# A change to a kernel

A Trainium2 kernel in Tile. Each change is traced through the code before it is run; then its result is given, and at the end why.

## The inputs

From the reference program:

~~~python
D_MODEL = 1024
BATCH = 1
SEQ = 256
DEPTH = 2
D_MIX = 2 * D_MODEL
SSD_WIDTH = D_MIX // 2
SSD_HEAD_DIM = 64
SSD_HEADS = SSD_WIDTH // SSD_HEAD_DIM
SSD_GROUPS = 2
SSD_STATE = 64
SSD_CONV = 4
SSD_CHUNK = 128
D_XBC = SSD_WIDTH + 2 * SSD_GROUPS * SSD_STATE
D_SSD_IN = SSD_WIDTH + D_XBC + SSD_HEADS
MLSTM_WIDTH = D_MIX // 4
MLSTM_HEAD_DIM = 128
MLSTM_HEADS = MLSTM_WIDTH // MLSTM_HEAD_DIM
MLSTM_CONV = 4
MLSTM_CHUNK = 128
D_MLSTM_IN = 2 * MLSTM_WIDTH + 2 * MLSTM_HEADS
RWKV_WIDTH = D_MIX // 4
RWKV_HEAD_DIM = 64
RWKV_HEADS = RWKV_WIDTH // RWKV_HEAD_DIM
RWKV_DECAY_RANK = 64
RWKV_AAA_RANK = 64
RWKV_GATE_RANK = 128
D_RWKV_IN = 3 * RWKV_WIDTH + RWKV_DECAY_RANK + RWKV_AAA_RANK + RWKV_GATE_RANK
D_IN = D_SSD_IN + D_MLSTM_IN + D_RWKV_IN
D_FF = 2816
FFN_HALF = 0.5
EPS = 1e-6
RWKV_GN_EPS = 64e-5
_first_inputs = first_inputs
_narrow_inputs = first_inputs
DEPTH_2 = 1
ATTN_WIDTH = D_MODEL // 2
CONV_WIDTH = D_MODEL - ATTN_WIDTH
HEAD_DIM = 64
CONV_K = 3
def setup_inputs(seed=0):
    out = dict(first_inputs(seed))
    for name, value in second_inputs(seed + 1).items():
        if name != "x":
            out[name + "_2"] = value
    return out
def setup_inputs(seed=0):
    import zlib
    import numpy as np
    out = dict(_drawn_inputs(seed))
    spreads = {}
    factors = {}
    for name, (base, spread) in spreads.items():
        noise = np.random.default_rng([zlib.crc32(name.encode()), seed]).standard_normal(out[name].shape)
        drawn = base * np.exp(spread * noise) if base else spread * noise
        out[name] = jnp.asarray(drawn.astype(out[name].dtype))
    for name, factor in factors.items():
        out[name] = (out[name] * factor).astype(out[name].dtype)
    return out
~~~

## The kernel

This version passes the check below. Parts that the changes do not touch are left out, as marked.

~~~python
import math
import re
from contextlib import ExitStack
import concourse.bass as bass
import concourse.tile as tile
from concourse import mybir
F32 = mybir.dt.float32
F32R = mybir.dt.float32r
I32 = mybir.dt.int32
AF = mybir.ActivationFunctionType
OP = mybir.AluOpType
AX = mybir.AxisListType
PSUM = bass.MemoryType.PSUM
T = 256
D = 1024
DT = D // 128
FF = 2816
FT = FF // 128
LAYERS = 2
EPS = 1e-6
GN_EPS = 64e-5
DECAY = math.exp(-0.5)
NEG = -1e30
RING = 40
WARM = 3
DENSE = 0.3
W_OUT = ((("rwkv0", "rwkv1"), (12, 13, 14, 15)), (("ssd",), (0, 1, 2, 3, 4, 5, 6, 7)), (("mlstm",), (8, 9, 10, 11)))
IN_TILES = (["wa", "gl"] + [f"{n}{j}" for n in "krv" for j in (0, 1)] + ["dtg"]
            + [f"{n}{j}" for n in "krv" for j in (2, 3)] + [f"xb{i}" for i in (8, 9, 0, 1, 2, 3, 4, 5, 6, 7)]
            + [f"z{i}" for i in range(8)] + [f"xm{i}" for i in range(4)] + [f"o{i}" for i in range(4)])
IN_INDEX = {n: i for i, n in enumerate(IN_TILES)}
N_BLOCKS = LAYERS * (2 * (2 * FT * DT + FT * DT) + len(IN_TILES) * DT + 16 * DT) \
    + (24 * DT + DT * DT + 2 * FT * DT + FT * DT)
N_CHUNKS = N_BLOCKS // 8
PARAMS = []
for _l in range(LAYERS):
    PARAMS += [(f"ffn1_norm{_l}", 8), (f"mix_norm{_l}", 8), (f"ffn2_norm{_l}", 8),
               (f"xb_w{_l}", 40), (f"xb_b{_l}", 10), (f"ssd_d{_l}", 8), (f"ssd_norm{_l}", 8),
               (f"xm_w{_l}", 16), (f"xm_b{_l}", 4), (f"mlstm_norm{_l}", 4), (f"dtg_b{_l}", 1),
               (f"a_log{_l}", 1), (f"mu{_l}", 14), (f"w0{_l}", 4), (f"a0{_l}", 4), (f"k_k{_l}", 4),
               (f"k_a{_l}", 4), (f"r_k{_l}", 4), (f"ln_w{_l}", 4), (f"ln_b{_l}", 4)]
PARAMS += [("final_norm", 8), ("c", 8), ("b_ada", 48), ("g_mix", 8), ("conv_w", 12), ("conv_b", 4),
           ("g_mixed", 8), ("g_ffn", 8), ("up_w", 132), ("up_b", 44), ("g_final", 8)]
PCOL = {}
_n = 0
for _name, _c in PARAMS:
    PCOL[_name] = _n
    _n += _c
N_PCOLS = _n
CONSTS = [("ident", 128), ("causal", 128), ("notcausal", 128), ("amask", 256), ("half16", 2), ("low16", 2), ("ident16", 256),
          ("seg64", 256), ("seg128", 256), ("segneg", 256), ("half", 2), ("blk2", 128), ("sign", 1)]
CCOL = {}
_n = 0
for _name, _c in CONSTS:
    CCOL[_name] = _n
    _n += _c
N_CCOLS = _n
def _program(tc, a, order, dbg=None):
    nc = tc.nc
    es = ExitStack()
    dbg = dbg or (lambda name, ap: None)
    V, S, G, PE = nc.vector, nc.scalar, nc.gpsimd, nc.tensor
    def pool(name, bufs=1, **kw):
        return es.enter_context(tc.tile_pool(name=name, bufs=bufs, **kw))
    const = pool("const")
    wp = pool("weights")
    act = pool("act")
    ps = pool("psum", 1, space=PSUM)
    dram = pool("dram", 1, space=bass.MemoryType.DRAM)
    x = const.tile([128, DT, T], F32, name="x")
    par = const.tile([128, N_PCOLS], F32, name="par")
    cst = const.tile([128, N_CCOLS], F32, name="cst")
    nc.sync.dma_start(par, a["par"])
    ones = const.tile([128, 1], F32, name="ones")
    V.memset(ones, 1.0)
    mhalf = const.tile([128, 1], F32, name="mhalf")
    V.memset(mhalf, -0.5)
    warm = act.tile([128, 512], F32, name="tmp", bufs=2)
    V.memset(warm, 0.0)
    p = ps.tile([128, 512], F32, name="st")
    for _ in range(WARM):
        PE.matmul(p, warm[:, 0:128], warm, start=True, stop=True)
    def P(name, j=0, n=1):
        c = PCOL[name] + j
        return par[:, c:c + n]
    def C(name, j=0, n=None):
        c = CCOL[name] + j
        return cst[:, c:c + (dict(CONSTS)[name] - j if n is None else n)]
    ident = C("ident")
    chunks = {}
    def chunk(ci):
        if ci in chunks or ci >= N_CHUNKS:
            return
        raw = wp.tile([128, 1024], F32, name="raw", bufs=3)
        nc.sync.dma_start(raw, a["ws"][ci])
        hi = wp.tile([128, 1024], F32R, name="whi", bufs=3)
        lo = wp.tile([128, 1024], F32R, name="wlo", bufs=3)
        S.copy(hi, raw)
        V.tensor_sub(lo, raw, hi.bitcast(F32))
        chunks[ci] = (hi, lo)
    def block(mat, l, k, m):
        i = len(order)
        order.append((mat, l, k, m))
        ci, b = divmod(i, 8)
        for c in range(ci, ci + 3):
            chunk(c)
        hi, lo = chunks[ci]
        if b == 7:
            del chunks[ci - 1 if ci - 1 in chunks else ci]
        return hi[:, b * 128:b * 128 + 128], lo[:, b * 128:b * 128 + 128]
    def mm(p, blk, xh, xl, start, stop):
        h, lo = block(*blk)
        PE.matmul(p, h, xh, start=start, stop=False, skip_group_check=True)
        PE.matmul(p, h, xl, start=False, stop=False, skip_group_check=True)
        PE.matmul(p, lo, xh, start=False, stop=stop, skip_group_check=True)
    def bank():
        return ps.tile([128, 2, T], F32, name="d", bufs=3)
    def dense(p, mat, l, m, K, xs, k0=0):
        for k in range(K):
            mm(p, (mat, l, k0 + k, m), xs[0][:, k], xs[1][:, k], k == 0, k == K - 1)
    def dense2(mat, l, ms, K, xs):
        p = bank()
        for i, m in enumerate(ms):
            dense(p[:, i], mat, l, m, K, xs)
        return p
    def group(mat, l, ms, K, xs, lead):
        pp = [bank(), bank()]
        def step(i, m, k):
            mm(pp[i // 2][:, i % 2], (mat, l, k, m), xs[0][:, k], xs[1][:, k], k == 0 and i % 2 == 0, k == K - 1)
        for i, m in enumerate(ms):
            for k in range(lead):
                step(i, m, k)
        for k in range(lead, K):
            for i, m in enumerate(ms):
                step(i, m, k)
        return pp
    def split(src, hi, lo):
        S.copy(hi, src)
        V.tensor_sub(lo, src, hi.bitcast(F32))
    def mps(shape=(128, 512), tag="m"):
        return ps.tile(list(shape), F32, name=tag, bufs=4 if tag == "m" else 1)
    def rsqrt(dst, m, n):
        G.tensor_tensor(dst, m, mhalf.to_broadcast([128, n]), op=OP.pow)
    def stat_rstd(accs, width, eps, chain=False):
# ... lines 145 to 151 left out
        m = act.tile([128, 2, 4], F32, name="stm", bufs=2)
        def root(c0, c1):
            rsqrt(m[:, 1, c0:c1], m[:, 0, c0:c1], c1 - c0)
        if chain:
# ... lines 156 to 162 left out
            V.tensor_mul(m[:, 1, 2:4], m[:, 1, 2:4], r)
        else:
            V.tensor_scalar(m[:, 0, :2 * n], p[:, :2 * n], 1.0 / width, eps, op0=OP.mult, op1=OP.add)
            root(0, 2 * n)
        out = []
        p2 = mps(tag="st")
        for i in range(n):
# ... lines 170 to 173 left out
            rb = act.tile([128, T], F32, name="rb", bufs=2)
# ... lines 175 to 177 left out
    def big(dtype=F32R):
        return act.tile([128, DT, T], dtype, name="big", bufs=4)
    def pair():
        return big(), big()
    def tmp():
        return act.tile([128, 2, T], F32, name="tmp", bufs=2)
    def new_acc():
        return act.tile([128, 2, T], F32, name="acc", bufs=2)
    def add_square(acc, js, src, gain=None):
        u = js[0] % 2
        a = acc[:, u:u + len(js)]
        sq = a if js[0] < 2 else tmp()[:, :len(js)]
        if gain:
            for i, j in enumerate(js):
                S.activation(sq[:, i], src[:, i], AF.Square, scale=P(gain, j))
        else:
            S.activation(sq, src, AF.Square)
        if js[0] >= 2:
            V.tensor_add(a, a, sq)
    OUTS = ((0, 1), (2, 3), (4, 5), (6,), (7,))
    def cut(t, js):
        return t[:, js[0]:js[-1] + 1]
    def gained(js, xg, gain):
        for j in js:
            S.activation(xg[0][:, j], x[:, j], AF.Copy, scale=P(gain, j))
        for j in js:
            V.scalar_tensor_tensor(xg[1][:, j], x[:, j], P(gain, j), xg[0][:, j].bitcast(F32),
                                   op0=OP.mult, op1=OP.subtract)
    def prep(js, acc, xg=None, gain=None):
        add_square(acc, js, cut(x, js))
        if gain:
            gained(js, xg, gain)
    def normalize(rb, gain):
        xn = pair()
        for j in range(0, DT, 2):
            n = tmp()
            for i in (j, j + 1):
                V.scalar_tensor_tensor(n[:, i - j], x[:, i], P(gain, i), rb, op0=OP.mult, op1=OP.mult)
            split(n, xn[0][:, j:j + 2], xn[1][:, j:j + 2])
        return xn
    def ffn(l, which, acc, xg, next_gain):
        with tc.tile_pool(name=f"ffn{which}{l}", bufs=1) as fp:
            gu, dn = f"ffn{which}_w_gate_up", f"ffn{which}_w_down"
            rb, = stat_rstd([acc], D, EPS)
            xn = normalize(rb, f"ffn{which}_norm{l}")
            hh = fp.tile([128, FT, T], F32R, name="hh")
            hl = fp.tile([128, FT, T], F32R, name="hl")
            for t in range(FT):
                if t in (0, 2):
                    pp = group(gu, l, (t, FT + t, t + 1, FT + t + 1), DT, xn if t else xg, 2 if t else 6)
                p = pp[t % 2] if t < 4 else dense2(gu, l, (t, FT + t), DT, xn)
                s = fp.tile([128, T], F32, name="s", bufs=2)
                h = fp.tile([128, T], F32, name="h", bufs=2)
                if t < 2:
                    g2 = fp.tile([128, T], F32, name="g2", bufs=2)
                    V.tensor_mul(g2, p[:, 0], rb)
                    S.activation(s, g2, AF.Silu)
                    V.tensor_mul(s, s, rb)
                else:
                    S.activation(s, p[:, 0], AF.Silu)
                V.tensor_mul(h, s, p[:, 1])
                split(h, hh[:, t], hl[:, t])
                if (l, which) == (LAYERS - 1, 2):
                    if t < 16:
                        ada_load(t)
                        ada(t)
                    else:
                        ada_load(t)
            if (l, which) == (LAYERS - 1, 2):
# ... lines 247 to 249 left out
            acc = new_acc()
            xg = new_acc() if last else pair()
            for js in OUTS:
                p = dense2(dn, l, js, FT, (hh, hl))[:, :len(js)]
                V.scalar_tensor_tensor(cut(x, js), p, 0.5, cut(x, js), op0=OP.mult, op1=OP.add)
                if last:
                    add_square(acc, js, cut(x, js))
                    add_square(xg, js, cut(x, js), "final_norm")
                else:
                    prep(js, acc, xg, next_gain)
        return acc, xg
    def conv_silu(p, raw, dst, w, b, js, taps):
        for i, j in enumerate(js):
            S.activation(dst[:, i], p[:, i], AF.Identity, bias=P(b, j), scale=P(w, j * taps + taps - 1))
        S.copy(raw, p)
        for i, j in enumerate(js):
            for k in range(taps - 2, -1, -1):
                d = taps - 1 - k
                V.scalar_tensor_tensor(dst[:, i, d:], raw[:, i, :T - d], P(w, j * taps + k), dst[:, i, d:],
                                       op0=OP.mult, op1=OP.add)
        S.activation(dst, dst, AF.Silu)
    def bc(ap, shape):
        return ap.to_broadcast(shape)
    def mixers(l, acc, xg):
        mx = ExitStack()
        mp = mx.enter_context(tc.tile_pool(name=f"mix{l}", bufs=1))
        def ring(*shape, dtype=F32):
            return mp.tile(list(shape), dtype, name="w2", bufs=RING)
        def weight(i):
            w = ring(128, 512)
            nc.sync.dma_start(w, a["small"][l, i])
            return w
        nka = mp.tile([128, 4], F32, name="nka")
        V.tensor_scalar(nka, P(f"k_a{l}", 0, 4), -1.0, None, op0=OP.mult)
        omm = mp.tile([128, 14], F32, name="omm")
        V.tensor_scalar(omm, P(f"mu{l}", 0, 14), -1.0, 1.0, op0=OP.mult, op1=OP.add)
        def shifted(src, dst, j):
            for i in range(2):
                S.activation(dst[:, i], src[:, i], AF.Copy, scale=omm[:, j + i:j + i + 1])
            raw = src
            if src.space == PSUM:
                raw = ring(128, 2, T)
                S.copy(raw, src)
            for i in range(2):
                V.scalar_tensor_tensor(dst[:, i, 1:], raw[:, i, :T - 1], P(f"mu{l}", j + i), dst[:, i, 1:],
                                       op0=OP.mult, op1=OP.add)
        def scaled(p):
            n = ring(128, 2, T)
            V.tensor_mul(n, p, bc(rb.unsqueeze(1), [128, 2, T]))
            return n
        rb, = stat_rstd([acc], D, EPS)
        xn = normalize(rb, f"mix_norm{l}")
        wagl = mp.tile([128, 2, T], F32, name="wagl")
        b = {"wagl": wagl, "wup": weight(0), "gup": weight(1), "nka": nka}
        pre = {}
        p, pre["k0"] = group("w_in", l, (0, 1, 2, 3), DT, xg, 6)
        shifted(scaled(p), wagl, 12)
        S.activation(wagl[0:64, 0], wagl[0:64, 0], AF.Tanh)
        S.activation(wagl[:, 1], wagl[:, 1], AF.Sigmoid)
        def w_in(name):
            kind, i = re.match(r"([a-z]+)(\d*)", name).groups()
            m = IN_INDEX[name]
            if kind == "dtg":
                p = bank()[:, 0]
                dense(p, "w_in", l, m, DT, xn)
                b["dg"] = ring(128, 2, T)[:, 0]
                S.activation(b["dg"], p, AF.Identity, bias=P(f"dtg_b{l}"))
                return
            i = int(i)
            js = (i, i + 1)
            if name == "r0":
                pre["r0"], pre["v0"] = group("w_in", l, (m, m + 1, m + 2, m + 3), DT, xn, 2)
            p = pre[name] if name in pre else dense2("w_in", l, (m, m + 1), DT, xn)
            if name == "k0":
                p = scaled(p)
            if kind in ("r", "k", "v"):
                b[name] = ring(128, 2, T)
                shifted(p, b[name], {"r": 0, "k": 4, "v": 8}[kind] + i)
            elif kind == "xm":
                b["xm", i // 2], b["xc", i // 2] = ring(128, 2, T), ring(128, 2, T)
                conv_silu(p, b["xm", i // 2], b["xc", i // 2], f"xm_w{l}", f"xm_b{l}", js, 4)
            elif kind == "o":
                b["so", i // 2] = ring(128, 2, T)
                S.activation(b["so", i // 2], p, AF.Sigmoid)
            elif kind == "z":
                if i == 0:
                    b["sz"] = big(F32)
                S.activation(b["sz"][:, i:i + 2], p, AF.Silu)
            else:
                if i == 8:
                    b["xs"] = big(F32)
                    b["bcT"] = ring(128, 2, T)
                dst = cut(b["xs"], js) if i < 8 else b["bcT"]
                conv_silu(p, ring(128, 2, T), dst, f"xb_w{l}", f"xb_b{l}", js, 4)
        nxt = []
        def w_out(js, ks, last):
            p = bank()[:, :len(js)]
            for u, j in enumerate(js):
                for i, k in enumerate(ks):
                    hi, lo = b["y", k]
                    mm(p[:, u], ("w_out", l, k, j), hi, lo, i == 0, i == len(ks) - 1)
            V.tensor_add(cut(x, js), cut(x, js), p)
            if last:
                if js[0] == 0:
                    nxt.extend((new_acc(), pair()))
                prep(js, *nxt, f"ffn2_norm{l}")
        work = [(n, (), DENSE * (8 if n == "dtg" else 16), lambda n=n: w_in(n)) for n in IN_TILES[2:]
                if n == "dtg" or int(n[-1]) % 2 == 0]
        for i, (need, ks) in enumerate(W_OUT):
            last = i == len(W_OUT) - 1
            for js in OUTS if last else ((0, 1), (2, 3), (4, 5), (6, 7)):
                work.append((None, need, DENSE * len(ks) * len(js), lambda js=js, ks=ks, last=last: w_out(js, ks, last)))
        weave(work, [rwkv(l, 0, mp, ring, b), rwkv(l, 1, mp, ring, b), gates(l, mp, ring, b),
                     ssd(l, mp, ring, b), mlstm(l, mp, ring, weight, b)])
        mx.close()
        return nxt
    def weave(work, gens):
        done, now = {}, 0.0
        chains = [[0.0, g, None] for g in gens]
        work = list(work)
        while work or chains:
            free = [c for c in chains if c[2] is None or c[2] in done]
            c = min(free, key=lambda c: max(c[0], done.get(c[2], 0.0))) if free else None
            if c:
                c[0] = max(c[0], done.get(c[2], 0.0))
            ready = work and all(n in done for n in work[0][1])
            if c and (not ready or c[0] <= now):
                c[2] = None
                try:
                    r = next(c[1])
                except StopIteration as e:
                    chains.remove(c)
                    done[e.value] = c[0]
                    continue
                if isinstance(r, str):
                    c[2] = r
                else:
                    c[0] += r
            else:
                name, need, cost, fn = work.pop(0)
                now = max([now] + [done[n] for n in need])
                fn()
                now += cost
                if name:
                    done[name] = now
    def rwkv(l, hf, mp, ring, b):
        hp = (2 * hf, 2 * hf + 1)
        wagl, wu, gu = b["wagl"], b["wup"], b["gup"]
        if hf:
            yield "v0"
        def two(name):
            return P(f"{name}{l}", 2 * hf, 2)
        sg, aa = ring(128, 2, T), ring(128, 2, T)
        pd, pa = mps(), mps()
        for j, h in enumerate(hp):
            PE.matmul(pd[:, j * T:(j + 1) * T], wu[0:64, h * 128:(h + 1) * 128], wagl[0:64, 0], start=True, stop=True)
            PE.matmul(pa[:, j * T:(j + 1) * T], wu[64:128, h * 128:(h + 1) * 128], wagl[64:128, 0], start=True, stop=True)
        for j, h in enumerate(hp):
            S.activation(sg[:, j], pd[:, j * T:(j + 1) * T], AF.Sigmoid, bias=P(f"w0{l}", h))
            S.activation(aa[:, j], pa[:, j * T:(j + 1) * T], AF.Sigmoid, bias=P(f"a0{l}", h))
        yield 2.0
        lc, pin = ring(128, 2, T), ring(128, 2, T)
        for j in range(2):
            V.tensor_tensor_scan(lc[:, j], C("seg64"), sg[:, j], 0.0, op0=OP.mult, op1=OP.add)
        V.tensor_sub(sg, lc, sg)
        pinv, pex = lc, sg
        S.activation(pin, lc, AF.Exp, scale=-DECAY)
        S.activation(pinv, lc, AF.Exp, scale=DECAY)
        S.activation(pex, sg, AF.Exp, scale=-DECAY)
        pc = mp.tile([128, 2, 4], F32, name="pc", bufs=2)
        V.tensor_copy(pc, pin[:, :, 63:T:64])
        yield 4.0
        yield f"k{2 * hf}"
        k2 = b[f"k{2 * hf}"]
        kk, sq = ring(128, 2, T), ring(128, 2, T)
        V.tensor_mul(kk, k2, bc(two("k_k").unsqueeze(2), [128, 2, T]))
        S.activation(sq, kk, AF.Square)
        pst = mps()
        for t in range(2):
            for j in range(2):
                c = (t * 2 + j) * 2
                PE.matmul(pst[:, c:c + 2], sq[:, j, t * 128:t * 128 + 128], C("half"), start=True, stop=True)
        yield 2.0
        st = mp.tile([128, 2, 8], F32, name="kkst", bufs=2)
        V.tensor_scalar(st[:, 0], pst[:, :8], 1e-12, None, op0=OP.max)
        rsqrt(st[:, 1], st[:, 0], 8)
        wide = ring(128, 8, 64)
        S.copy(wide, bc(st[:, 1].unsqueeze(2), [128, 8, 64]))
        yield 3.0
        p = mps()
# ... lines 440 to 443 left out
                          ident, start=True, stop=True)
        yield 1.0
        V.tensor_mul(kk, kk, p.rearrange("p (h t) -> p h t", h=2))
        for j, h in enumerate(hp):
            S.activation(sq[:, j], aa[:, j], AF.Identity, bias=b["nka"][:, h:h + 1], scale=P(f"k_a{l}", h))
        V.scalar_tensor_tensor(k2, sq, 1.0, k2, op0=OP.add, op1=OP.mult)
        V.tensor_mul(aa, kk, aa)
        yield 3.0
        yield f"r{2 * hf}"
        r2 = b[f"r{2 * hf}"]
        bk = [ring(128, 4, 2, 64) for _ in range(2)]
        qk = [ring(128, 4, 2, 64) for _ in range(2)]
        def slot(t, same):
            v = t.rearrange("p (g e) s i -> p g (e s) i", e=2)
            return v[:, :, 0:4:3, :] if same else v[:, :, 1:3, :]
        def c64(t):
            return t.rearrange("p (m e i) -> p m e i", m=2, e=2)
        for j in range(2):
            V.tensor_mul(slot(bk[j], True), c64(k2[:, j]), c64(pinv[:, j]))
            V.tensor_mul(slot(bk[j], False), c64(aa[:, j]), c64(pinv[:, j]))
            V.tensor_mul(slot(qk[j], True), c64(r2[:, j]), c64(pin[:, j]))
            V.tensor_mul(slot(qk[j], False), c64(kk[:, j]), c64(pex[:, j]))
            yield 1.5
        am = mp.tile([128, 4, 4, 128], F32, name="am", bufs=2)
        for j in range(2):
            pp = [mps(), mps()]
            for c in range(4):
                for e in range(2):
                    lo = slice(e * 64, e * 64 + 64)
                    PE.matmul(pp[e][:, c * 128:c * 128 + 128], bk[j][lo, c].rearrange("p s i -> p (s i)"),
                              qk[j][lo, c].rearrange("p s i -> p (s i)"), start=True, stop=True)
            for e in range(2):
                V.tensor_mul(am[:, 2 * j + e].rearrange("p (m e) i -> p m (e i)", e=2),
                             pp[e].rearrange("p (m i) -> p m i", m=2), bc(C("amask").unsqueeze(1), [128, 2, 256]))
            yield 2.0
        UH = (slice(64, 128), slice(0, 64))
        KKS = (1, 0)
        grp = [slice(32 * i, 32 * i + 32) for i in range(4)]
        ex, et, sub, cols = ring(128, 16, 2, 16), ring(128, 16, 2, 16), ring(128, 2, 16, 16), []
        G.memset(ex, 0.0)
        msk = C("half16")
        amv = am.rearrange("p h (m e) (s i) -> p (h m) e s i", e=2, s=2)
        for i, g in enumerate(grp):
            e = 1 - i // 2
            src = amv[g, :, e, KKS[e], 32 * (i % 2):32 * (i % 2) + 32].rearrange("p s (b i) -> p s b i", b=2)
            V.tensor_mul(ex[g, :, :, 0:8].rearrange("p i b s -> p s b i"), src,
                         bc(msk[g].unsqueeze(1).unsqueeze(3), [32, 8, 2, 16]))
        V.transpose(et.rearrange("p i b s -> p (i b s)"), ex.rearrange("p i b s -> p (i b s)"))
        N, X = sub[:, 0], sub[:, 1]
        V.tensor_add(N, et[:, :, 0], et[:, :, 1])
        G.tensor_copy(X, C("ident16").rearrange("p (i j) -> p i j", i=16))
        yield 3.0
        rk = sq
        V.tensor_mul(rk, r2, k2)
        rki = mp.tile([128, 2, 2], F32, name="rki", bufs=2)
        for j, h in enumerate(hp):
            V.tensor_scalar(rki[:, j], C("half"), P(f"r_k{l}", h), None, op0=OP.mult)
        pst = mps()
        for t in range(2):
            for j in range(2):
                c = (t * 2 + j) * 2
                PE.matmul(pst[:, c:c + 2], rk[:, j, t * 128:t * 128 + 128], rki[:, j], start=True, stop=True)
        bon = mp.tile([128, 8], F32, name="bon", bufs=2)
        V.tensor_copy(bon, pst[:, :8])
        yield 1.0
        bkn01, bkn2 = ring(128, 2, 2, 128), ring(128, 2, 128)
        bkn = [bkn01[:, 0], bkn01[:, 1], bkn2]
        for c in range(3):
            p = mps()
            for j in range(2):
                PE.transpose(p[:, j * 128:j * 128 + 128], bk[j][:, c].rearrange("p s i -> p (s i)"), ident)
            S.copy(bkn[c], p[:, :256].rearrange("p (h i) -> p h i", h=2))
            yield 1.0
        yield f"v{2 * hf}"
        v2 = b[f"v{2 * hf}"]
        uv = [ring(128, 2, 4, 64) for _ in range(2)]
        p = mps()
        for m in range(2):
            for j in range(2):
                PE.transpose(p[:, (m * 2 + j) * 128:(m * 2 + j) * 128 + 128], v2[:, j, m * 128:m * 128 + 128], ident)
        vb = ring(128, 8, 64)
        V.tensor_mul(vb, p.rearrange("p (g i) -> p g i", g=8), bc(bon.unsqueeze(2), [128, 8, 64]))
        for m in range(2):
            pv = p[:, m * 256:m * 256 + 256].rearrange("p (h i) -> p h i", h=4)
            S.copy(uv[m][0:64, 0], pv[0:64])
            S.copy(uv[m][64:128, 1], pv[64:128])
        yield 1.0
        tmp = mp.tile([128, 64], F32, name="tmp16", bufs=2)
        for j in range(15):
            sh = [128, 15 - j, j + 1]
            tv = tmp[:, :sh[1] * sh[2]].rearrange("p (i c) -> p i c", i=sh[1])
            V.tensor_mul(tv, bc(N[:, j + 1:, j:j + 1], sh), bc(X[:, j:j + 1, 0:j + 1], sh))
            V.tensor_sub(X[:, j + 1:, 0:j + 1], X[:, j + 1:, 0:j + 1], tv)
            if j % 3 == 2:
                yield 1.5
        Tm, TT = ring(128, 8, 64), ring(128, 8, 64)
        for dst, xv in ((Tm, X.rearrange("p i c -> p c i")), (TT, X)):
            G.memset(dst, 0.0)
            for h in range(2):
                S.activation(ex[:, :, h], xv, AF.Copy, scale=msk[:, h:h + 1])
            V.transpose(et.rearrange("p i b s -> p (i b s)"), ex.rearrange("p i b s -> p (i b s)"))
            for i, g in enumerate(grp):
                o = 32 * (i % 2)
                S.copy(dst[g, :, o:o + 32].rearrange("p s (b c) -> p s b c", b=2),
                       et[g, :, :, 0:8].rearrange("p c b s -> p s b c"))
            yield 2.0
        def abT(h, m, e):
            return am[UH[e], h, 2 * m + e, KKS[e] * 64:KKS[e] * 64 + 64]
        def g8(t):
            return t.rearrange("p (g i) -> p g i", g=8)
        for lev in range(2):
            Z = ring(128, 8, 64)
            G.memset(Z, 0.0)
            pz = mps()
            for g in range(8):
                for e in range(2):
                    PE.matmul(pz[UH[e], g * 64:g * 64 + 64], abT(g // 2, g % 2, e), Tm[UH[e], g], start=True, stop=True)
            yield 1.5
            if lev == 0:
                for u in range(2):
                    S.activation(Z[:, :, 32 * u:32 * u + 16], g8(pz)[:, :, 32 * u:32 * u + 16], AF.Copy,
                                 scale=C("low16", u, 1))
            else:
                for g in (grp[1], grp[3]):
                    S.copy(Z[g, :, 0:32], g8(pz)[g, :, 0:32])
            px, pt = mps() if lev < 1 else None, mps()
            for g in range(8):
                for e in range(2):
                    if lev < 1:
                        PE.matmul(px[UH[e], g * 64:g * 64 + 64], TT[UH[e], g], Z[UH[e], g], start=True, stop=True)
                    PE.matmul(pt[UH[e], g * 64:g * 64 + 64], Z[UH[e], g], TT[UH[e], g], start=True, stop=True)
            yield 2.0
            if lev < 1:
                V.tensor_sub(Tm, Tm, g8(px))
            V.tensor_sub(TT, TT, g8(pt))
            yield 1.0
        yn = ring(128, 2, 4, 64)
        s0 = None
        for c in range(4):
            m, e = divmod(c, 2)
            uh, vh = UH[e], UH[1 - e]
            kks, rs = KKS[e], 1 - KKS[e]
            w = slice(0, 256)
            def h4(t):
                return t[:, w].rearrange("p (h i) -> p h i", h=4)
            x1 = mps()
            if c:
                for j in range(2):
                    PE.matmul(x1[:, j * 128:j * 128 + 128], qk[j][:, c].rearrange("p s i -> p (s i)"), s0[:, j],
                              start=(j == 0), stop=False, skip_group_check=True)
            for h in range(4):
                PE.matmul(x1[uh, h * 64:h * 64 + 64], am[vh, h, c, kks * 64:kks * 64 + 64], uv[m][vh, e, h],
                          start=(c == 0 and h == 0), stop=True, skip_group_check=True)
            R = mp.tile([128, 4, 64], F32, name="R", bufs=2)
            S.copy(R[uh], h4(x1)[uh])
            yield 1.5
            x2 = mps()
            for h in range(4):
                PE.matmul(x2[uh, h * 64:h * 64 + 64], TT[uh, 2 * h + m], R[uh, h], start=True, stop=True)
            S.activation(uv[m][uh, e], h4(x2)[uh], AF.Copy, scale=-1.0)
            yield 1.5
            if c < 3:
                x3 = mps()
                for j in range(2):
                    PE.matmul(x3[:, j * 128:j * 128 + 128], bkn[c][:, j],
                              uv[m][:, e, 2 * j:2 * j + 2].rearrange("p h i -> p (h i)"), start=True, stop=True)
                sn = mp.tile([128, 2, 128], F32, name="S", bufs=2)
                x3v = x3[:, :256].rearrange("p (h i) -> p h i", h=2)
                if c:
                    V.tensor_add(sn, s0, x3v)
                    x3v = sn
                for j in range(2):
                    V.scalar_tensor_tensor(sn[:, j], x3v[:, j], pc[:, j, c:c + 1], C("blk2"), op0=OP.mult, op1=OP.mult)
                s0 = sn
                yield 1.5
            for h in range(4):
                PE.matmul(x1[vh, h * 64:h * 64 + 64], am[:, h, c, rs * 64:rs * 64 + 64], uv[m][:, e, h],
                          start=(c == 0 and h == 0), stop=True, skip_group_check=True)
            S.copy(yn[vh, m], h4(x1)[vh])
        yield 1.0
        yv = yn.rearrange("p m h i -> p (m h) i")
        lst = mp.tile([128, 4, 8], F32, name="lst", bufs=2)
        V.tensor_reduce(lst[:, 0], yv, AX.X, OP.add)
        V.tensor_scalar(lst[:, 0], lst[:, 0], 1.0 / 64, None, op0=OP.mult)
        V.tensor_tensor(yv, yv, bc(lst[:, 0].unsqueeze(2), [128, 8, 64]), op=OP.subtract)
        ysq = ring(128, 8, 64)
        S.activation(ysq, yv, AF.Square)
        V.tensor_reduce(lst[:, 1], ysq, AX.X, OP.add)
        V.tensor_scalar(lst[:, 2], lst[:, 1], 1.0 / 64, GN_EPS, op0=OP.mult, op1=OP.add)
        yield 3.0
        rsqrt(lst[:, 3], lst[:, 2], 8)
        yield 2.5
        V.tensor_tensor(yv, yv, bc(lst[:, 3].unsqueeze(2), [128, 8, 64]), op=OP.mult)
        yield 1.0
        p, pb, pg = mps(), mps(), mps()
        for j, h in enumerate(hp):
            for t in range(2):
                cols = slice(j * T + t * 128, j * T + t * 128 + 128)
                PE.transpose(p[:, cols], yn[:, t, 2 * j:2 * j + 2].rearrange("p h i -> p (h i)"), ident)
                c = (t * 2 + j) * 2
                PE.transpose(pb[:, cols], vb[:, c:c + 2].rearrange("p h i -> p (h i)"), ident)
            PE.matmul(pg[:, j * T:(j + 1) * T], gu[:, h * 128:(h + 1) * 128], wagl[:, 1], start=True, stop=True)
        o = ring(128, 2, T)
        for j, h in enumerate(hp):
            S.activation(o[:, j], p[:, j * T:(j + 1) * T], AF.Identity, bias=P(f"ln_b{l}", h), scale=P(f"ln_w{l}", h))
        V.tensor_add(o, o, pb.rearrange("p (h t) -> p h t", h=2))
        V.tensor_mul(o, o, pg.rearrange("p (h t) -> p h t", h=2))
        dbg(f"rw_y{l}_{hf}", o)
        yield 3.0
        publish(b, 12 + 2 * hf, o, ring)
        return f"rwkv{hf}"
    def publish(b, k, o, ring):
        yh, yl = ring(128, 2, T, dtype=F32R), ring(128, 2, T, dtype=F32R)
        split(o, yh, yl)
        for j in range(2):
            b["y", k + j] = yh[:, j], yl[:, j]
    def gates(l, mp, ring, b):
        yield "dtg"
        dg = b["dg"]
        e0, e1 = ring(128, 2, T), ring(128, 2, T)
        w = slice(0, 64)
        S.activation(e0[w, 0], dg[w], AF.Abs)
        S.activation(e0[w, 0], e0[w, 0], AF.Exp, scale=-1.0)
        V.tensor_scalar(e0[w, 1], e0[w, 0], 1.0, None, op0=OP.add)
        S.activation(e1[w, 0], e0[w, 1], AF.Ln)
        V.tensor_scalar(e1[w, 1], e0[w, 1], 1.0, None, op0=OP.subtract)
        V.tensor_sub(e0[w, 0], e0[w, 0], e1[w, 1])
        S.activation(e0[w, 1], e1[w, 0], AF.Exp, scale=-1.0)
# ... lines 672 to 680 left out
        na = mp.tile([16, 1], F32, name="na")
# ... lines 682 to 700 left out
        nat = mp.tile([128, 2, 128], F32, name="nat")
# ... lines 702 to 705 left out
        da = dram.tile([16, T], F32, name="da", bufs=2)
        dw = dram.tile([4, T + 1], F32, name="dw", bufs=2)
# ... lines 708 to 712 left out
    def mlstm(l, mp, ring, weight, b):
# ... lines 714 to 719 left out
        we0 = mp.tile([128, 4], F32, name="we0")
# ... lines 721 to 725 left out
        ISQ = 128 ** -0.5
# ... lines 727 to 750 left out
        we = mp.tile([128, 4], F32, name="we")
# ... lines 752 to 767 left out
        emt = mp.tile([128, 2, 4], F32, name="emt")
        S.activation(emt, nat[:, :, 64:68], AF.Exp, scale=-1.0)
        vw = ring(128, 4, 128)
        V.tensor_mul(vw, vn[0], bc(we.unsqueeze(2), [128, 4, 128]))
        cT = ring(128, 4, 128)
        cn = mp.tile([128, 4], F32, name="cn")
# ... lines 774 to 812 left out
        den = mp.tile([128, 4, 8], F32, name="den")
# ... lines 814 to 827 left out
        for q in range(2):
            p = mps()
            for j in range(2):
                h = 2 * q + j
                for c in range(2):
                    PE.matmul(p[:, j * T + c * 128:j * T + c * 128 + 128],
                              bc(den[:, 3, c * 4 + h:c * 4 + h + 1], [128, 128]), ident, start=True, stop=True)
            for j in range(2):
                V.scalar_tensor_tensor(np_[q][:, j], np_[q][:, j], P(f"mlstm_norm{l}", 2 * q + j),
# ... lines 837 to 841 left out
    def ssd(l, mp, ring, b):
# ... lines 843 to 851 left out
        for g in range(2):
            V.tensor_mul(cbm[:, :, g], pcb[g][:, :T].rearrange("p (c i) -> p c i", c=2),
                         bc(C("causal").unsqueeze(1), [128, 2, 128]))
        bn = mp.tile([128, 128], F32, name="bn")
        p = mps()
# ... lines 857 to 861 left out
        dte = mp.tile([128, 16], F32, name="dte")
        aend = mp.tile([128, 16], F32, name="aend")
# ... lines 864 to 868 left out
        for g in range(2):
            yield f"xb{4 * g + 2}"
            hs = slice(g * 8, g * 8 + 8)
            for c in range(2):
# ... lines 873 to 876 left out
                V.tensor_mul(xdt[c, g], p.rearrange("p (h i) -> p h i", h=8),
                             bc(nat[:, c, 96 + g * 8:104 + g * 8].unsqueeze(2), [128, 8, 64]))
                yield 1.5
            xde = ring(128, 8, 64)
            V.tensor_mul(xde, xdt[0, g], bc(dte[:, hs].unsqueeze(2), [128, 8, 64]))
            PE.matmul(pst[g * 64:g * 64 + 64, :], bn[:, g * 64:g * 64 + 64],
                      xde.rearrange("p h i -> p (h i)"), start=True, stop=True)
# ... lines 884 to 887 left out
        for q in range(2):
# ... lines 889 to 893 left out
            S.activation(t, t, AF.Exp)
            V.tensor_mul(t, t, bc(bcT[:, 1:2, 128:256], [128, 4, 128]))
            yield 2.0
        accs = [ring(128, 2, T), ring(128, 2, T)]
        for q in range(4):
# ... lines 899 to 902 left out
            for c in range(2):
# ... lines 904 to 907 left out
                S.activation(t, t, AF.Exp, scale=-1.0)
                V.tensor_mul(t, t, bc(cbm[:, c, g:g + 1], [128, 4, 128]))
                gd.append(t)
                yield 2.0
# ... lines 912 to 928 left out
            if q % 2 == 0:
                S.activation(accs[g], cut(xs, js), AF.Square)
            else:
                sq = ring(128, 2, T)
                S.activation(sq, cut(xs, js), AF.Square)
# ... lines 934 to 948 left out
    sc = const.tile([128, DT], F32, name="sc")
    mod = const.tile([128, 48], F32, name="mod")
    ada_ps, ada_w = {}, {}
    def ada_load(unit):
        if unit == 0:
            S.activation(sc, P("c", 0, 8), AF.Silu)
        w = ada_w[unit] = ada_w["pool"].tile([128, 4, T], F32, name="ada", bufs=8)
        nc.sync.dma_start(w, a["ada"][unit])
    def ada(unit):
# ... lines 958 to 966 left out
        row = ada_w["pool"].tile([128, T], F32, name="row")
# ... lines 968 to 974 left out
    def modulate(rb, gain, shift):
        xn = pair()
        for j in range(DT):
            n = tmp()[:, 0]
            V.scalar_tensor_tensor(n, x[:, j], gain[:, j:j + 1], rb, op0=OP.mult, op1=OP.mult)
            S.activation(xn[0][:, j], n, AF.Identity, bias=shift[:, j:j + 1])
            V.scalar_tensor_tensor(xn[1][:, j], n, shift[:, j:j + 1], xn[0][:, j].bitcast(F32),
                                   op0=OP.add, op1=OP.subtract)
        return xn
    def taps3(p, dst, raw, w, b, js):
        for i, j in enumerate(js):
            S.activation(dst[:, i], p[:, i], AF.Identity, bias=P(b, j), scale=P(w, 3 * j + 2))
        if raw is not p:
            S.copy(raw, p)
        for i, j in enumerate(js):
            for k in (1, 0):
                d = 2 - k
                V.scalar_tensor_tensor(dst[:, i, d:], raw[:, i, :T - d], P(w, 3 * j + k), dst[:, i, d:],
                                       op0=OP.mult, op1=OP.add)
    def second(acc, acc2):
        a1 = const.tile([128, 2, DT], F32, name="a1")
# ... lines 996 to 1000 left out
        with tc.tile_pool(name="attn", bufs=1) as mp:
            xn = modulate(rb2, a1[:, 0], mod[:, 0:8])
            for j in range(DT):
                V.scalar_tensor_tensor(x[:, j], x[:, j], P("final_norm", j), rb, op0=OP.mult, op1=OP.mult)
            dbg("x1", x)
            ab = mp.tile([128, 8, 384], F32, name="ab")
            nc.sync.dma_start(ab, a["abias"])
            mixed = [[mp.tile([128, 4, T], F32R, name=f"m{h}{i}") for h in "hl"] for i in range(2)]
            at, cv = (mp.tile([128, 4, T], F32, name=n) for n in ("at", "cv"))
            accs = [new_acc(), new_acc()]
            def proj(*ms):
                return dense2("w_in_2", 0, ms, DT, xn)
            pre = group("w_in_2", 0, (0, 4, 8, 9), DT, xn, 0)
            for i in range(4):
                qk = mp.tile([128, 2, T], F32, name="qk", bufs=2)
                S.copy(qk, proj(i, 4 + i) if i else pre[0])
                qT, kT = qk[:, 0], qk[:, 1]
                if i % 2 == 0:
                    vt = mp.tile([128, 2, T], F32, name="vt", bufs=2)
                    S.copy(vt, proj(8 + i, 9 + i) if i else pre[1])
                vT = vt[:, i % 2]
                pv = mps()
                for t in range(2):
                    PE.transpose(pv[:, t * 128:t * 128 + 128], vT[:, t * 128:t * 128 + 128], ident)
                vn = mp.tile([128, 2, 128], F32, name="vn", bufs=2)
                S.copy(vn, pv[:, :T].rearrange("p (t i) -> p t i", t=2))
                po = mps((128, T))
                for e in range(2):
# ... lines 1029 to 1033 left out
                    s = mp.tile([128, 384], F32, name="s", bufs=2)
                    V.scalar_tensor_tensor(s, p[:, :384], 64 ** -0.5, ab[:, h], op0=OP.mult, op1=OP.add)
                    st = mp.tile([128, 3, 2], F32, name="ast", bufs=2)
# ... lines 1037 to 1045 left out
                    sT = mp.tile([128, 384], F32, name="sT", bufs=2)
# ... lines 1047 to 1056 left out
            for i in (0, 2):
                js = (i, i + 1)
                raw = mp.tile([128, 2, T], F32, name="raw", bufs=2)
# ... lines 1060 to 1066 left out
            def mixed_norm(i):
                rb, = stat_rstd([accs[i]], 512, EPS)
                hi, lo = mixed[i]
                src = (at, cv)[i]
                for j in range(4):
                    V.scalar_tensor_tensor(src[:, j], src[:, j], P("g_mixed", 4 * i + j), rb, op0=OP.mult, op1=OP.mult)
                dbg(f"mixed{i}", src)
                for j in (0, 2):
                    split(src[:, j:j + 2], hi[:, j:j + 2], lo[:, j:j + 2])
            def half(p, js, i, first, last):
                for u, j in enumerate(js):
                    for k in range(4):
                        mm(p[:, u], ("w_out_2", 0, 4 * i + k, j), mixed[i][0][:, k], mixed[i][1][:, k],
                           first and u == 0 and k == 0, last and k == 3)
# ... lines 1081 to 1098 left out
        with tc.tile_pool(name="ffn_2", bufs=1) as fp:
            V.scalar_tensor_tensor(a1[:, 1], mod[:, 32:40], 1.0, P("g_ffn", 0, 8), op0=OP.add, op1=OP.mult)
            rb, = stat_rstd([acc], D, EPS)
            for u in range(40, 48):
                ada(u)
            xn = modulate(rb, a1[:, 1], mod[:, 24:32])
            hh = fp.tile([128, FT, T], F32R, name="hh")
            hl = fp.tile([128, FT, T], F32R, name="hl")
            for t in range(FT):
                if t == 0:
                    pp = group("w_up_2", 0, (0, FT, 1, FT + 1), DT, xn, 0)
                p = pp[t] if t < 2 else dense2("w_up_2", 0, (t, FT + t), DT, xn)
                vg = fp.tile([128, 2, T], F32, name="up", bufs=2)
                taps3(p, vg, fp.tile([128, 2, T], F32, name="raw", bufs=2), "up_w", "up_b", (t, FT + t))
# ... lines 1113 to 1138 left out
    for l in range(LAYERS):
        acc, xg = ffn(l, 1, acc, xg, f"mix_norm{l}")
        dbg(f"xa{l}", x)
        acc, xg = mixers(l, acc, xg)
        dbg(f"xb{l}", x)
        if l == LAYERS - 1:
            ada_w["pool"] = pool("ada")
        acc, xg = ffn(l, 2, acc, xg, f"ffn1_norm{l + 1}" if l + 1 < LAYERS else None)
        dbg(f"xc{l}", x)
    second(acc, xg)
    es.close()
def _consts():
# ... lines 1151 to 1162 left out
    c["seg64"] = np.tile((tt % 64 != 0).astype(float), (128, 1))
    c["seg128"] = np.tile((tt % 128 != 0).astype(float), (128, 1))
    c["segneg"] = np.tile(np.where(tt % 128 == 0, NEG, 0.0), (128, 1))
# ... lines 1166 to 1168 left out
    c["ident16"] = np.tile(np.eye(16).reshape(1, 256), (128, 1))
# ... lines 1170 to 1172 left out
def _alibi():
    import numpy as np
    i = np.arange(128)
    out = np.empty((128, 8, 384), np.float32)
    for h in range(8):
        slope = np.float32(2.0) ** np.float32(-(h + 1))
        for t, (c, w) in enumerate(((0, 128), (128, 256))):
            dist = (t * 128 + i[:, None] - np.arange(w)[None, :]).astype(np.float32)
            out[:, h, c:c + w] = np.where(dist >= 0, -slope * dist, np.float32(NEG))
    return out
def _cols(v):
    return v.reshape(-1, 128).T
# ... lines 1185 to 1221 left out
def _w_in(w):
    import numpy as np
    zxb, dt = w[:, 0:2304], w[:, 2304:2320]
    ml, rw = w[:, 2320:3352], w[:, 3352:]
    dtg = np.zeros((D, 128), np.float32)
    dtg[:, 0:16] = dt
    dtg[:, 64:68] = ml[:, 1024:1028]
    dtg[:, 32:36] = ml[:, 1028:1032]
    src = {"dtg": dtg, "wa": rw[:, 1536:1664], "gl": rw[:, 1664:1792]}
    for i in range(10):
        s = slice(i * 128, i * 128 + 128)
        if i < 8:
            src[f"z{i}"] = zxb[:, s]
        src[f"xb{i}"] = zxb[:, 1024:][:, s]
        if i < 4:
            src[f"r{i}"], src[f"k{i}"], src[f"v{i}"] = rw[:, s], rw[:, 512:][:, s], rw[:, 1024:][:, s]
            src[f"xm{i}"], src[f"o{i}"] = ml[:, s], ml[:, 512:][:, s]
    return np.concatenate([src[n] for n in IN_TILES], 1)
def _pack(inp, order):
    import numpy as np
    mats = {}
    for l in range(LAYERS):
        for n in ("ffn1_w_gate_up", "ffn1_w_down", "w_out", "ffn2_w_gate_up", "ffn2_w_down"):
            mats[n, l] = inp[n][l]
        mats["w_in", l] = _w_in(inp["w_in"][l])
    for n in ("w_in_2", "w_out_2", "w_up_2", "w_down_2"):
        mats[n, 0] = inp[n][0]
# ... lines 1249 to 1267 left out
_SHAPES = {
# ... lines 1269 to 1271 left out
def kernel(**inputs):
# ... lines 1273 to 1277 left out
    aps = {n: nc.dram_tensor(n, s, F32, kind="ExternalInput").ap() for n, s in _SHAPES.items()}
    aps["out"] = nc.dram_tensor("out", (128, DT, T), F32, kind="ExternalOutput").ap()
# ... lines 1280 to 1286 left out
~~~

## The check

Each version is built for the chip and then run in the instruction-level simulator with its race detector on. The run must end, and the outputs must be finite and agree with the reference within bounds. A version can fail by a data race, a semaphore race, a deadlock, NaN or inf, wrong values, a read of memory that it has not written, or a refusal by the build. The simulator fills memory that was never written with NaN and refuses most reads of bytes that still belong to an earlier tile. Tile gives a tile its slot at its first write; tiles of one tag take their slots in the order in which the code first writes them, while other ready work may be reordered; a deadlock over slots is found when the kernel is built. The race detector takes semaphore waits and drains, with what follows from them, as order. Queue order serves between TensorE's matmuls and transposes, except in the row-tile case below; on another engine it does not order a compute instruction's write after an earlier compute instruction's read, whatever the distance. It also counts as data races, when nothing orders them, two engines on one PSUM bank and 32-partition quadrant, reads included; two matmuls from different row tiles of one tiling mode into one bank and quadrant; and two Pool instructions in which different Q7 cores both read or both write the same 16 partitions, the cores being counted from each operand's start partition. A wait on an engine's compute instruction covers its earlier compute instructions. Most reads of SBUF or PSUM bytes last written under another tensor's name are refused, padding included.

## Change 1, to the kernel above

~~~diff
--- before.py
+++ after.py
@@ -21,12 +21,12 @@
 GN_EPS = 64e-5
 DECAY = math.exp(-0.5)
 NEG = -1e30
-RING = 40
+RING = 39
 WARM = 3
 DENSE = 0.3
 W_OUT = ((("rwkv0", "rwkv1"), (12, 13, 14, 15)), (("ssd",), (0, 1, 2, 3, 4, 5, 6, 7)), (("mlstm",), (8, 9, 10, 11)))
-IN_TILES = (["wa", "gl"] + [f"{n}{j}" for n in "krv" for j in (0, 1)] + ["dtg"]
-            + [f"{n}{j}" for n in "krv" for j in (2, 3)] + [f"xb{i}" for i in (8, 9, 0, 1, 2, 3, 4, 5, 6, 7)]
+IN_TILES = (["wa", "gl"] + [f"{n}{i}" for n in "kr" for i in range(4)] + [f"v{i}" for i in range(4)] + ["dtg"]
+            + [f"xb{i}" for i in (8, 9, 0, 1, 2, 3, 4, 5, 6, 7)]
             + [f"z{i}" for i in range(8)] + [f"xm{i}" for i in range(4)] + [f"o{i}" for i in range(4)])
 IN_INDEX = {n: i for i, n in enumerate(IN_TILES)}
 N_BLOCKS = LAYERS * (2 * (2 * FT * DT + FT * DT) + len(IN_TILES) * DT + 16 * DT) \
@@ -317,8 +317,8 @@
                 return
             i = int(i)
             js = (i, i + 1)
-            if name == "r0":
-                pre["r0"], pre["v0"] = group("w_in", l, (m, m + 1, m + 2, m + 3), DT, xn, 2)
+            if m == 4:
+                pre[name], pre[IN_TILES[6]] = group("w_in", l, (m, m + 1, m + 2, m + 3), DT, xn, 2)
             p = pre[name] if name in pre else dense2("w_in", l, (m, m + 1), DT, xn)
             if name == "k0":
                 p = scaled(p)
@@ -381,7 +381,9 @@
                     chains.remove(c)
                     done[e.value] = c[0]
                     continue
-                if isinstance(r, str):
+                if isinstance(r, tuple):
+                    done[r[1]] = c[0]
+                elif isinstance(r, str):
                     c[2] = r
                 else:
                     c[0] += r
@@ -395,8 +397,6 @@
     def rwkv(l, hf, mp, ring, b):
         hp = (2 * hf, 2 * hf + 1)
         wagl, wu, gu = b["wagl"], b["wup"], b["gup"]
-        if hf:
-            yield "v0"
         def two(name):
             return P(f"{name}{l}", 2 * hf, 2)
         sg, aa = ring(128, 2, T), ring(128, 2, T)
@@ -479,7 +479,9 @@
         UH = (slice(64, 128), slice(0, 64))
         KKS = (1, 0)
         grp = [slice(32 * i, 32 * i + 32) for i in range(4)]
-        ex, et, sub, cols = ring(128, 16, 2, 16), ring(128, 16, 2, 16), ring(128, 2, 16, 16), []
+        ex, et = ring(128, 16, 2, 16), ring(128, 16, 2, 16)
+        if "N" not in b:
+            b["N"], b["X"] = ring(128, 2, 16, 16), ring(128, 2, 16, 16)
         G.memset(ex, 0.0)
         msk = C("half16")
         amv = am.rearrange("p h (m e) (s i) -> p (h m) e s i", e=2, s=2)
@@ -489,8 +491,8 @@
             V.tensor_mul(ex[g, :, :, 0:8].rearrange("p i b s -> p s b i"), src,
                          bc(msk[g].unsqueeze(1).unsqueeze(3), [32, 8, 2, 16]))
         V.transpose(et.rearrange("p i b s -> p (i b s)"), ex.rearrange("p i b s -> p (i b s)"))
-        N, X = sub[:, 0], sub[:, 1]
-        V.tensor_add(N, et[:, :, 0], et[:, :, 1])
+        N, X = b["N"], b["X"][:, hf]
+        V.tensor_add(N[:, hf], et[:, :, 0], et[:, :, 1])
         G.tensor_copy(X, C("ident16").rearrange("p (i j) -> p i j", i=16))
         yield 3.0
         rk = sq
@@ -528,14 +530,21 @@
             S.copy(uv[m][0:64, 0], pv[0:64])
             S.copy(uv[m][64:128, 1], pv[64:128])
         yield 1.0
-        tmp = mp.tile([128, 64], F32, name="tmp16", bufs=2)
-        for j in range(15):
-            sh = [128, 15 - j, j + 1]
-            tv = tmp[:, :sh[1] * sh[2]].rearrange("p (i c) -> p i c", i=sh[1])
-            V.tensor_mul(tv, bc(N[:, j + 1:, j:j + 1], sh), bc(X[:, j:j + 1, 0:j + 1], sh))
-            V.tensor_sub(X[:, j + 1:, 0:j + 1], X[:, j + 1:, 0:j + 1], tv)
-            if j % 3 == 2:
-                yield 1.5
+        yield ("done", f"N{hf}")
+        if hf == 0:
+            yield "inverse"
+        else:
+            yield "N0"
+            tmp = mp.tile([128, 128], F32, name="tmp16", bufs=2)
+            XX = b["X"]
+            for j in range(15):
+                sh = [128, 2, 15 - j, j + 1]
+                tv = tmp[:, :2 * sh[2] * sh[3]].rearrange("p (h i c) -> p h i c", h=2, i=sh[2])
+                V.tensor_mul(tv, bc(N[:, :, j + 1:, j:j + 1], sh), bc(XX[:, :, j:j + 1, 0:j + 1], sh))
+                V.tensor_sub(XX[:, :, j + 1:, 0:j + 1], XX[:, :, j + 1:, 0:j + 1], tv)
+                if j % 5 == 4:
+                    yield 2.0
+            yield ("done", "inverse")
         Tm, TT = ring(128, 8, 64), ring(128, 8, 64)
         for dst, xv in ((Tm, X.rearrange("p i c -> p c i")), (TT, X)):
             G.memset(dst, 0.0)
@@ -607,7 +616,7 @@
                 for j in range(2):
                     PE.matmul(x3[:, j * 128:j * 128 + 128], bkn[c][:, j],
                               uv[m][:, e, 2 * j:2 * j + 2].rearrange("p h i -> p (h i)"), start=True, stop=True)
-                sn = mp.tile([128, 2, 128], F32, name="S", bufs=2)
+                sn = mp.tile([128, 2, 128], F32, name="S", bufs=4)
                 x3v = x3[:, :256].rearrange("p (h i) -> p h i", h=2)
                 if c:
                     V.tensor_add(sn, s0, x3v)
~~~

### Trace

1. The hunks in order.
   - `RING` goes 40→39 (tag `w2`, 2048 B per partition per slot).
   - `IN_TILES` is reordered: wa, gl, k0-3, r0-3, v0-3, dtg, then xb, z, xm, o.
   - In `w_in`, the early `group` now fires at `m == 4`, not at `"r0"` (tag `d`, 3 banks).
   - `weave` accepts a tuple yield that marks a name as done.
   - `rwkv` drops `yield "v0"` for half 1.
   - `sub` per half becomes shared ring tiles `b["N"]` and `b["X"]`.
   - The 15-step inverse runs once for both halves, in half 1, with `tmp16` at 128 columns.
   - Tag `S` goes from 2 to 4 buffers.

2. Indices of the reorder. wa=0, gl=1, k0=2, k1=3, k2=4, k3=5, r0=6, r1=7, r2=8, r3=9, v0=10 to v3=13, dtg=14, xb8=15. The unchanged first call `group("w_in", l, (0, 1, 2, 3), ...)` still covers wa, gl, k0, k1, and `pre["k0"]` matches. At `m == 4` the name is `k2`; the group covers 4..7, that is k2, k3, r0, r1, and `IN_TILES[6]` is `r0`. So `pre["k2"]` and `pre["r0"]` get their own columns. Host side: `_w_in` ends in `for n in IN_TILES`, so its columns follow the list. The count is 41 before and after, so `N_BLOCKS` stands. `dtg` has m=14 and returns before the new test.

3. Does the group starve tag `d`? Two banks are taken at k2; the first is read in k2's `shifted`. The second waits for the next work item, r0, which finds its name in `pre` and calls no `bank()`. No bank is requested in between; a third exists anyway. The 32 blocks enter `order` in emission order, and `block` loads chunks from that same count. Closed.

4. `weave` by hand. A tuple is tested before `str`; `done[r[1]] = c[0]` is set with `c[2]` left None, so the chain continues. Half 0 emits ("done","N0") and then waits on "inverse". Half 1 emits ("done","N1"), then waits on "N0", then emits the loop, then marks "inverse".
   Could each wait on the other? N0 needs only k0, r0, v0; half 1 needs k2, r2, v2 and N0. Those work items have an empty `need`, so they are always ready, and the w_out items come after all of them. No circle. The name "N0" matches none of the work names.

5. Removing `yield "v0"`. That yield only delayed half 1. Its first lines read `wu`, `wagl` and `P(...)`; `wagl` has its Tanh and Sigmoid emitted before `weave` starts. Half 1 then stops at `yield "k2"` and `yield "r2"` before touching `b["k2"]` and `b["r2"]`, and at `yield "v2"` before `b["v2"]`. All are in the dictionary by then.

6. Shared N and X: who writes each half before the combined loop reads? Half 0: `V.tensor_add(N[:, hf], et[:, :, 0], et[:, :, 1])` and `G.tensor_copy(X, ...)`, both emitted before its ("done","N0"). Half 1 writes index 1 in the same way earlier in its own body. `b["N"]` is created by whichever half comes first, and `b` is new per layer. Each tile is 2·16·16·4 = 2048 B, the ring size. Both planes are written under the same tile names, so no unwritten read exists. Half 0 reads `X = b["X"][:, 0]` only after "inverse", so in code order the subtracts precede its reads, and Tile derives the V→S waits from those accesses.

7. The loop's shapes.
   - j=0: sh = [128,2,15,1], 30 elements.
   - j=7: [128,2,8,8], 128, exactly the new tile.
   - j=14: [128,2,1,15], 30.
   
   The operands have three free dims, like the `V.tensor_mul(ex[g...], [32,8,2,16])` already built. Row j is read while rows j+1.. are written, and `tensor_sub` is in place element for element. Is the same-engine read-after-write on `tmp` ordered? The Trainium skill's VectorE page says DRAIN alone does not make it safe; here both are Tile accesses to one tile, and Tile emits the semaphore. The arithmetic per half is the former one. Yields fall at j=4, 9, 14, and the last subtract precedes "inverse".

8. Tag `S`. With the halves nearly in step, half 0 and half 1 each hold `s0` while writing `sn`: four tiles. The order could be s1a, s1b, s2a, s2b; then s3a needs s1a's slot, which frees after chunk 1's x1 matmuls and the c=1 add, none of which needs s3a. If half 1 runs ahead, s1b, s2b, s3b, s1a also fit. Four closes this. `am`, `pc`, `bon`, `kkst`, `rki` and `lst` take one tile per half against 2 buffers. `R` frees after its x2 matmuls, which need no later R.

9. PSUM tag `m`, 4 buffers. The two `x1` tiles stay held across yields. The removed in-loop yields hold no PSUM tile, and half 0's wait for "inverse" comes when `p` has had all its readers emitted. `px` and `pt` of each half are read by subtracts that need no later `m` tile, so they drain however many queue behind. With two `x1` and one long `pst` of ssd, one buffer still serves x2, then x3. ssd's held banks in left-out lines cannot be listed.

10. Ring tag at 39: a cycle needs 39 held tiles, all released only through later ring tiles. At half 0's wait it holds qk 2, ex, et, bkn 2, uv 2, vb: 9. Half 1 at the same point: 9. With N, X and gup that is 21. After the inverse, Tm, TT and Z make 12 per half, 25 with gup, N and X being freed.
    Earlier, around bk/qk, each half has about 13: 26 plus gup, N, X and a raw copy, near 30.
    Times from the yields: v2 lands at 28.8 (31.2 before), half 1 enters the inverse near 34 and leaves near 40, where before its own loop ended near 53. Half 0 leaves 2.7 later. The rwkv chains then end near 80, about when xm arrives (79.2 and 84), so less of mlstm overlaps them than before. ssd's share, partly left out, sits on top of about 25, leaving some 14 slots. `dtg` comes at 31.2 rather than 16.8, so gates' tiles fall nearer the peak. No cycle shows in printed lines, but this margin is not proved.

11. Space: ring −2048, S +2·1024, tmp16 +2·256, net +512 B per partition. The total cannot be formed with lines left out.

12. Pool and engines. `G.memset`, `G.tensor_copy` and the pow op start at partition 0, so each Q7 core keeps its own 16 partitions. No new operand touches PSUM from Pool.

13. Weighing. The riskiest new access is the combined loop's read of `N[:, 0]` and `XX[:, 0]` written by the other generator; `yield "N0"` closes it, and `yield "inverse"` closes the way back. What remains open is ring and PSUM slot pressure beside ssd, and 512 B of space; neither is shown failing. The forecast is a pass.

Verdict before the run: it passes the check (chance of passing: 73 in 100).

### Result

The version passed the check.

## Why change 1 passed

A near version deadlocked:

~~~text
DeadlockException: Deadlock detected!
Tile S_4106 (needed by I-4107, InstTensorTensor from kernel.py::622) is waiting for a slot of tag 'S' (without tag= or offset=, a tile's tag is its name) of pool 'mix0' (bufs=2); all of that tag's slots are held by S_3975, S_3981.
Tile d_4828 (needed by I-4835, InstMatmult from kernel.py::113) is waiting for a slot of tag 'd' (without tag= or offset=, a tile's tag is its name) of pool 'psum' (bufs=3); all of that tag's slots are held by d_4438, d_4571, d_4701.
[cut]
~~~

From that version to this one:

~~~diff
--- before.py
+++ after.py
@@ -22,5 +22,5 @@
 DECAY = math.exp(-0.5)
 NEG = -1e30
-RING = 40
+RING = 39
 WARM = 3
 DENSE = 0.3
@@ -617,5 +617,5 @@
                     PE.matmul(x3[:, j * 128:j * 128 + 128], bkn[c][:, j],
                               uv[m][:, e, 2 * j:2 * j + 2].rearrange("p h i -> p (h i)"), start=True, stop=True)
-                sn = mp.tile([128, 2, 128], F32, name="S", bufs=2)
+                sn = mp.tile([128, 2, 128], F32, name="S", bufs=4)
                 x3v = x3[:, :256].rearrange("p (h i) -> p h i", h=2)
                 if c:
~~~

The riskiest spot is tag `S`. In `V.tensor_add(sn, s0, x3v)` the old state is read by the instruction that makes the first write of the new one, so the old slot cannot be released before the new slot is granted. Each rwkv half in its chunk loop therefore needs two slots.

The shared inverse releases both halves together. By `weave`'s costs both resume at 40.2 and start the chunk loop near 53.2, so their states interleave. With `bufs=4`, both halves can hold an old and a new state, and no cycle forms.

The near version had `bufs=2`. Its message says `S_4106`, wanted by an `InstTensorTensor`, waits while `S_3975` and `S_3981` hold both slots. The instruction is that add: counted from the header of the second hunk, it stands on line 622. The two holders are likely the first states of the two halves. The line for `d_4828` is likely a consequence of the same stall; the cut message does not prove it.

In the kernel before the change two slots were enough because the two halves' uses of `S` did not overlap. By the same costs half 0 emits its last `S` write near 62.5 and half 1 its first near 69.1, kept apart by the later k2 and the separate inverses.

The deciding rule is the page's statement on slots: a slot is given at first write, in code order within a tag, and slot deadlocks are found at build.

The trace in hindsight. The forecast was right, and step 8 decided it: it counts four live tiles, since half 0 and half 1 "each hold `s0` while writing `sn`", which is what the near version's message shows for two slots.

Step 13 did not carry that forward; it ranks the shared N and X read first, though the near run broke on `S`. The times in step 10 recount correctly (28.8, 34.2, 40.2, about 53.1 before, 2.7 later, 80.2), as do the 41 tiles of step 2 and the 128 elements of step 7. 

Steps 9 to 11 rested on left-out `ssd`, `gates` and `mlstm` lines. The pass settles their doubts about ring slots, PSUM slots and space for this build; the chip was not run.

To carry over. When a change brings two generators that were staggered into step, recount each shared tag whose new tile is first written by the instruction that still reads the old one: each generator needs two slots at once.
